# A change to a kernel

A Trainium2 kernel in Tile. Each change is traced through the code before it is run; then its result is given, and at the end why.

## The inputs

From the reference program:

~~~python
D_MODEL = 1024
BATCH = 1
SEQ = 256
DEPTH = 2
GRID_W = 64
CTX_LEN = 256
N_HEADS = 8
N_KV_HEADS = 2
HEAD_DIM = 128
Q_PER_KV = N_HEADS // N_KV_HEADS
ROPE_THETA = 10000.0
Q_BLOCK = 128
GLA_HEADS = 4
GLA_DK = D_MODEL // 2 // GLA_HEADS
GLA_DV = D_MODEL // GLA_HEADS
GLA_RANK = 16
GLA_TAU = 16.0
GLA_CHUNK = 64
CONV_CH = D_MODEL
CONV_WIDTH = 31
D_FF = -(-8 * D_MODEL // (3 * 256)) * 256
ALPHA = (2.0 * DEPTH) ** 0.25
BETA = (8.0 * DEPTH) ** -0.25
NORM_EPS = 1e-6
ATT_Q = N_HEADS * HEAD_DIM
ATT_KV = N_KV_HEADS * HEAD_DIM
GLA_K = GLA_HEADS * GLA_DK
GLA_V = GLA_HEADS * GLA_DV
N_BRANCH = 3
MEM_SPLITS = (ATT_KV, ATT_KV, GLA_K, GLA_V, 2 * GLA_RANK)
REST_SPLITS = (ATT_Q, GLA_K, GLA_V, 2 * CONV_CH, N_BRANCH * D_MODEL)
MEM_COLS = sum(MEM_SPLITS)
IN_COLS = MEM_COLS + sum(REST_SPLITS)
HEAD_DIM_2 = 64
FOX_HEADS = 4
NSA_HEADS = 8
NSA_KV_GROUPS = 2
DIL_HEADS = 4
MIX_WIDTH = (FOX_HEADS + NSA_HEADS + DIL_HEADS) * HEAD_DIM_2
ROPE_THETA_2 = 500000.0
def setup_inputs(seed=0):
    out = dict(first_inputs(seed))
    for name, value in second_inputs(seed + 1).items():
        if name != "x":
            out[name + "_2"] = value
    return out
def setup_inputs(seed=0):
    import zlib
    import numpy as np
    out = dict(_drawn_inputs(seed))
    spreads = {}
    factors = {'ctx': 3.836,
     'c_ctx': 3.323,
     'b_ada': 3.673,
     'q_norm': 39.428,
     'k_norm': 42.207,
     'gla_w_a2': 8.0,
     'gla_b_a': 5.391,
     'gla_norm': 60.843,
     'conv_b_dw': 8.0,
     'conv_ln_g': 31.841,
     'conv_ln_b': 28.435,
     'b_nsa_gate_2': 8.0,
     'cmp_pos_k_2': 4.086,
     'conv_b_2': 4.732}
    for name, (base, spread) in spreads.items():
        noise = np.random.default_rng([zlib.crc32(name.encode()), seed]).standard_normal(out[name].shape)
        drawn = base * np.exp(spread * noise) if base else spread * noise
        out[name] = jnp.asarray(drawn.astype(out[name].dtype))
    for name, factor in factors.items():
        out[name] = (out[name] * factor).astype(out[name].dtype)
    return out
~~~

## The kernel

This version passes the check below. Parts that the changes do not touch are left out, as marked.

~~~python
import math
from contextlib import ExitStack, contextmanager
import numpy as np
import concourse.bass as bass
import concourse.tile as tile
from concourse import mybir
F32 = mybir.dt.float32
F32R = mybir.dt.float32r
BF16 = mybir.dt.bfloat16
I32 = mybir.dt.int32
U8 = mybir.dt.uint8
AF = mybir.ActivationFunctionType
ALU = mybir.AluOpType
AX = mybir.AxisListType.X
PSUM = bass.MemoryType.PSUM
D = 1024
NEG = -1e30
EPS = 1e-6
N_PROJ2 = 2844
NROPE2 = 22
def together(**groups):
    return {t: g for g, tags in groups.items() for t in tags.split()}
SHARE = {
    'com': together(b4='tm bc qT sr x', th='th tg'),
    'mix': together(k2='kg vg kgT qgT mk', ch='a2 ga kw o z', gp='G p'),
    'ff': together(z='z tm'),
    'sec': together(h2='p pt qk zh zl'),
}
# ... lines 29 to 35 stand in the diff
    'mix': dict(k2=5, ch=4, lgh=2, lgl=2, st=4, gp=8, AT=3, qn=3, yc=9, mem=2, rtab=4),
    'ff': dict(z=11, zz=4, fth=4),
    'sec': dict(h2=22, proj=2, s2=4, s1=4, s1b=2, gx=2, lf=3, rp=4, vec2=2),
    'pg': dict(g=4),
    'pt': dict(t=4),
}
class Layout:
    def __init__(self):
        self.tiles, self.at = [], {}
    def add(self, name, w, nk, ncol):
        K, N = w.shape
        rows = []
        for c in range(0, N, ncol):
            row = []
            for k in range(0, K // 128, nk):
                t = w[k * 128:(k + nk) * 128, c:c + ncol]
                t = t.reshape(-1, 128, t.shape[1]).transpose(1, 0, 2)
                full = np.zeros((128, 2048), w.dtype)
                full[:, :t.shape[1] * t.shape[2]] = t.reshape(128, -1)
                row.append(len(self.tiles))
                self.tiles.append(full)
            rows.append(row)
        self.at[name] = rows
# ... lines 59 to 63 left out
    at = np.cumsum([0, 256, 256, 256, 4, 512, 128, 128, 128, 128, 128, 128, 24, 256, 256, 256])
# ... lines 65 to 67 left out
P2 = dict(nq=0, kc=512, ks=640, kw=768, dq=896, dk=1152, fq=1408, fk=1664, vs=1920, vw=2048, vc=2176, fv=2304,
# ... lines 69 to 91 left out
V2 = dict(an=0, fn=8, posk=16, posv=32, cw=48)
def constants():
# ... lines 94 to 114 left out
    at, parts, n = {}, [], 0
    for k, v in c.items():
        v = np.ascontiguousarray(np.broadcast_to(v, (128, v.shape[1])), dtype=np.float32)
        at[k] = (n, v.shape[1])
        parts.append(v)
        n += v.shape[1]
    return np.concatenate(parts, 1), at
LATER = 4000
class Core:
    def __init__(self, tc):
        self.tc, self.nc, self.n = tc, tc.nc, 0
    def tile(self, pool, shape, dt=F32, tag=None, bufs=None):
        self.n += 1
        kind = pool.name.rstrip('0123456789')
        tag = SHARE.get(kind, {}).get(tag, tag)
        n = bufs or BUFS[kind].get(tag, 1)
        return pool.tile(list(shape), dt, name=f"{tag}_{self.n}", tag=tag, bufs=n)
    @contextmanager
    def later(self, n):
        at = self.tc.cur_priority
# ... lines 135 to 137 left out
    def load(self, src, at=0, n=1024):
        raw = self.tile(self.W, [128, 1024], F32, 'raw')
# ... lines 140 to 147 left out
            hi = self.tile(self.W, [128, 1024], F32R, 'hi')
# ... lines 149 to 155 left out
        t.matmul(ps, a[0], b[0], start=first, stop=False)
        t.matmul(ps, a[0], b[1], start=False, stop=False)
        t.matmul(ps, a[1], b[0], start=False, stop=last)
    def gemm_f(self, ps, w, c0, X):
        for k, (hi, lo) in enumerate(w):
            self.mm3(ps, (hi[:, c0:c0 + 128], lo[:, c0:c0 + 128]), X(k), k == 0, k == len(w) - 1)
    def gemm_t(self, pss, X, tiles):
        k0 = 0
        for last, make in [(i == len(tiles) - 1, m) for i, m in enumerate(tiles)]:
            w = make()
            for t, ps in enumerate(pss):
                s = slice(t * 128, t * 128 + 128)
                for k, b in enumerate(w):
# ... lines 169 to 171 left out
    def small(self, fam, n=8):
        return self.tile(self.S, [128, 8], F32, 's_' + fam)[:, :n]
    def rsqrt(self, v, eps, fam, n=1):
        a, b = self.small(fam, n), self.small(fam, n)
        self.nc.vector.tensor_scalar(a, v, eps, None, op0=ALU.add)
        self.nc.gpsimd.tensor_tensor(b, a, self.mhalf[:, :n], op=ALU.pow)
        return b
    def stats(self, chunks, fam):
        st = self.tile(self.S, [128, 2, 6], F32, 'st_' + fam)
        for i, c in enumerate(chunks):
            self.nc.vector.bn_stats(st[:, i], c)
        mv = self.small(fam)
        self.nc.vector.bn_aggr(mv[:, :2], st[:, :len(chunks)])
        return mv
    def square_mean(self, mv, fam):
        m2 = self.small(fam, 1)
        self.nc.vector.scalar_tensor_tensor(m2, mv[:, 0:1], mv[:, 0:1], mv[:, 1:2], op0=ALU.mult, op1=ALU.add)
        return m2
    def halves(self, x):
        return [x[:, :512], x[:, 512:]]
    def pair(self):
        t = self.tile(self.A, [128, 2, 8, 256], F32R, 'b16')
        return t[:, 0], t[:, 1]
    def row_tile(self, r):
        b = self.tile(self.A, [128, D], F32, 'bc')
        self.nc.sync.dma_start(b, r.to_broadcast([128, D]))
        return b
    def split(self, shape, src, tag, scale=None, pool=None):
        pool = pool or self.P
        hi = self.tile(pool, shape, F32R, tag + 'h')
        lo = self.tile(pool, shape, F32R, tag + 'l')
        self.split_to(hi, lo, src, scale)
        return hi, lo
    def split_to(self, hi, lo, src, scale=None):
        if scale is None:
            self.nc.scalar.copy(hi, src)
            self.nc.vector.tensor_sub(lo, src, hi.bitcast(F32))
        else:
            self.nc.scalar.activation(hi, src, AF.Copy, scale=scale)
            self.nc.vector.scalar_tensor_tensor(lo, src, scale, hi.bitcast(F32), op0=ALU.mult, op1=ALU.subtract)
class Second(Core):
    def positions(self, pos):
        nc = self.nc
        pi = self.tile(self.S, [128, 2], I32, 'pi')
        with nc.allow_non_contiguous_dma(reason="256 positions"):
            nc.sync.dma_start(pi, pos.rearrange("o (t p) -> p (o t)", p=128))
        pf = self.tile(self.S, [128, 2], F32, 'pf')
        nc.vector.tensor_copy(pf, pi)
        ang = self.tile(self.S, [128, 2, 8], F32, 'ang')
        for t in range(2):
            nc.vector.tensor_scalar(ang[:, t], self.c('freq'), pf[:, t:t + 1], None, op0=ALU.mult)
        k = self.tile(self.S, [128, 2, 8], F32, 'angk')
        big = 1.5 * 2.0 ** 23
        nc.vector.tensor_scalar(k, ang, 1.0 / (2 * math.pi), big, op0=ALU.mult, op1=ALU.add)
        nc.vector.tensor_scalar(k, k, big, None, op0=ALU.subtract)
        rest = 2 * math.pi
        for bits in (8, 9, 10, 24):
            m, e = math.frexp(rest)
            part = math.ldexp(round(math.ldexp(m, bits)), e - bits)
            rest -= part
            nc.vector.scalar_tensor_tensor(ang, k, -part, ang, op0=ALU.mult, op1=ALU.add)
        lim = 3.1415925
        nc.vector.tensor_scalar(ang, ang, lim, -lim, op0=ALU.min, op1=ALU.max)
        self.cs2 = self.tile(self.S, [128, 2, 2, 8], F32, 'cs2')
        neg = self.tile(self.S, [128, 2, 8], F32, 'angn')
        nc.vector.scalar_tensor_tensor(neg, ang, -1.0, ang, op0=ALU.mult, op1=ALU.max)
        nc.vector.tensor_scalar(neg, neg, -1.0, math.pi / 2, op0=ALU.mult, op1=ALU.add)
        nc.scalar.activation(self.cs2[:, 0], neg, AF.Sin)
        nc.scalar.activation(self.cs2[:, 1], ang, AF.Sin)
    def consts2(self):
        nc = self.nc
        self.identb = self.tile(self.P, [128, 128], BF16, 'identb')
        nc.vector.tensor_copy(self.identb, self.c('ident'))
        self.cmb = []
        for t in range(2):
            b = self.tile(self.P, [128, 512], BF16, f'cmb{t}')
            nc.vector.tensor_copy(b, self.c(f'cm{t}'))
# ... lines 249 to 261 stand in the diff
            for t in range(2):
                for j in range(2):
                    k = kp * 2 + j
                    nc.tensor.transpose(ps[:, j, t * 128:t * 128 + 128], xn[t][:, k * 128:k * 128 + 128], self.ident)
            for j in range(2):
                k = kp * 2 + j
                self.split_to(hi[:, k], lo[:, k], ps[:, j], g[:, k:k + 1])
        return hi, lo
# ... lines 270 to 286 stand in the diff
        nc = self.nc
        src = lambda name, c=0, k=0: W[at[name][c][k]]
        v = self.vec2[l]
        rb = self.tile(self.P, [128, 28], F32, 'rowb')
        nc.sync.dma_start(rb, row[:, 2048:].to_broadcast([128, 28]))
        hT = self.rms_hT(X, v[:, V2['an']:V2['an'] + 8])
        xs = lambda k: (hT[0][:, k], hT[1][:, k])
        pr = [self.tile(self.P, [128, N_PROJ2], F32, 'proj', bufs=2) for _ in range(2)]
        for c in range(6):
            n = 512 if c < 5 else 284
            pss = [self.tile(self.PG, [128, 512], F32, 'g')[:, :n] for _ in range(2)]
            self.gemm_t(pss, xs, [lambda h=h: self.weights(src('in' if c < 5 else 'inr', c if c < 5 else 0, h), 4, n) for h in range(2)])
            for t in range(2):
                nc.scalar.copy(pr[t][:, c * 512:c * 512 + n], pss[t])
        self.rope(pr)
        oT = self.attend(l, pr, v, rb, src)
        xs = lambda k: (oT[0][:, k], oT[1][:, k])
        def out(c):
            ps = [self.tile(self.PG, [128, 512], F32, 'g') for _ in range(2)]
            self.gemm_t(ps, xs, [lambda h=h: self.weights(src('out', c, h), 4, 512) for h in range(2)])
            return ps
        self.add_rms(X, out, row[:, :D])
# ... lines 309 to 311 left out
        for f in range(11):
            cc = []
            for half in range(2):
                w = self.weights(src('up', 2 * f + half), 8, 256)
# ... lines 316 to 319 left out
                for m in range(2):
                    ft = half * 22 + f * 2 + m
                    nc.scalar.activation(c[:, m], ps[:, m], AF.Identity, bias=cw[:, ft, 3:4], scale=cw[:, ft, 2:3])
# ... lines 323 to 325 left out
                cc.append(c)
            t = self.tile(self.P, [128, 2, 256], F32, 's2')
            nc.scalar.activation(t, cc[0], AF.Tanh, scale=0.5)
            nc.vector.scalar_tensor_tensor(t, t, 1.0, cc[0], op0=ALU.add, op1=ALU.mult)
            nc.vector.tensor_mul(t, t, cc[1])
            h, lo = self.split([128, 2, 256], t, 'z', 0.5)
            zh.append(h)
            zl.append(lo)
        zs = lambda k: (zh[k // 2][:, k % 2], zl[k // 2][:, k % 2])
        def down(c):
            ps = [self.tile(self.PG, [128, 512], F32, 'g') for _ in range(2)]
            self.gemm_t(ps, zs, [lambda h=h: self.weights(src('down', c, h), 4 if h < 5 else 2, 512) for h in range(6)])
            return ps
        self.add_rms(X, down, row[:, D:2 * D])
    def rope(self, pr):
        nc = self.nc
        for t in range(2):
# ... lines 343 to 346 left out
            a, b, c, d = [self.tile(self.P, [128, NROPE2, 8], F32, 'rp') for _ in range(4)]
# ... lines 348 to 353 left out
    def softmax(self, ps, nh, nk, rs=None):
        nc = self.nc
        mx = self.small('a', nh)
        nc.vector.reduce_max(mx, ps, axis=AX)
        nc.vector.tensor_scalar(mx, mx, -0.125, None, op0=ALU.mult)
        p = self.tile(self.P, [128, 512], F32, 'p')[:, :nh * nk].rearrange("p (h k) -> p h k", h=nh)
        sm = self.small('a', nh)
        for h in range(nh):
            nc.scalar.activation(p[:, h], ps[:, h], AF.Exp, bias=mx[:, h:h + 1], scale=0.125, accum_out=sm[:, h:h + 1])
        rc = self.small('a', nh)
        nc.vector.reciprocal(rc, sm)
        if rs is not None:
# ... lines 366 to 368 left out
    def transposed(self, blocks, nq=128):
        nc = self.nc
        ps = self.tile(self.PT, [128, 512], F32, 't')
        for i, b in enumerate(blocks):
# ... lines 373 to 381 left out
    def compress(self, pr, v, src):
        nc = self.nc
        out = []
        for t, col in (('k', P2['kc']), ('v', P2['vc'])):
# ... lines 386 to 396 left out
            for l2 in range(2):
                s = slice(l2 * 64, l2 * 64 + 64)
# ... lines 399 to 411 left out
            part = self.tile(self.P, [128, 512], F32, 's2')[:, :256]
            nc.scalar.copy(part, ph)
            pt = self.tile(self.PT, [128, 512], F32, 't')[:, :64].rearrange("p (h n) -> p h n", h=2)
            for h in range(2):
                nc.tensor.matmul(pt[:, h], part[:, h * 128:h * 128 + 128], self.c('i4'), start=True, stop=True)
# ... lines 417 to 422 left out
            nc.scalar.activation(u, u, AF.Tanh, scale=math.sqrt(2.0 / math.pi))
# ... lines 424 to 426 left out
            if t == 'k':
# ... lines 428 to 434 left out
                out.append(kT)
            else:
# ... lines 437 to 448 left out
                out.append(vc)
        return out
    def heads4(self, kind, base, t, pr, qk, crow, hi, lo):
# ... lines 452 to 454 left out
        for par in range(2):
# ... lines 456 to 462 left out
            s = slice(64 * par, 64 * par + 64)
# ... lines 464 to 471 left out
            PS.append(self.softmax(ps, 2, nk))
# ... lines 473 to 475 left out
        for h in range(4):
            s = slice(64 * (h % 2), 64 * (h % 2) + 64)
# ... lines 478 to 480 left out
        ts = slice(t * 128, t * 128 + 128)
        self.split_to(hi[:, base:base + 2, ts], lo[:, base:base + 2, ts], po)
    def attend(self, l, pr, v, rb, src):
# ... lines 484 to 491 left out
        nc.scalar.activation(ga, ga, AF.Tanh, scale=0.5)
        nc.vector.tensor_scalar(ga, ga, 0.5, 0.5, op0=ALU.mult, op1=ALU.add)
        nc.scalar.activation(e, z, AF.Abs)
        nc.scalar.activation(e, e, AF.Exp, scale=-1.0)
        nc.scalar.activation(e, e, AF.Ln, bias=1.0)
        nc.vector.scalar_tensor_tensor(lf, z, 0.0, e, op0=ALU.min, op1=ALU.subtract)
# ... lines 498 to 522 left out
        hi, lo = self.pair()
# ... lines 524 to 528 left out
        for t in range(2):
            nk = 128 * (t + 1)
            sc = self.tile(self.P, [128, 8, 16], F32, 's1')
            for g in range(2):
                s = slice(64 * g, 64 * g + 64)
# ... lines 534 to 537 left out
            mx = self.small('a')
            nc.vector.reduce_max(mx, sc, axis=AX)
            nc.vector.tensor_sub(sc, sc, mx[:, :, None].to_broadcast([128, 8, 16]))
            nc.scalar.activation(sc, sc, AF.Exp, scale=0.125)
            nc.vector.tensor_mul(sc, sc, self.c('cmpm')[:, None, t * 16:t * 16 + 16].to_broadcast([128, 8, 16]))
            sm = self.small('a')
# ... lines 544 to 550 left out
            for w, (kn, gi) in enumerate((('ks', 1), ('kw', 2))):
                for g in range(2):
                    s = slice(64 * g, 64 * g + 64)
                    per = 4 // (t + 1)
                    Ps = []
                    for a in range(t + 1):
# ... lines 557 to 562 left out
                        Ps.append(self.softmax(ps, per, nk, ga[:, t, h0:h0 + per, gi]))
# ... lines 564 to 568 left out
            for g in range(2):
                s = slice(64 * g, 64 * g + 64)
                for w, vn in enumerate(('vs', 'vw')):
# ... lines 572 to 575 left out
            ts = slice(t * 128, t * 128 + 128)
# ... lines 577 to 579 left out
ALPHA = (2.0 * 2) ** 0.25
def lay_first(inp, l):
# ... lines 582 to 584 left out
    k, v, kg, vg, glr, q, qg, r, glu, gates = np.split(w, np.cumsum([256, 256, 512, 1024, 32, 1024, 512, 1024, 2048]), axis=1)
# ... lines 586 to 593 left out
    for i, n in enumerate(('att', 'gla', 'conv')):
        lay.add('g_' + n, gates[:, i * 1024:(i + 1) * 1024], 8, 256)
# ... lines 596 to 604 left out
    row = np.concatenate([inp[n][l] for n in ('ln1_g', 'ln1_b', 'ln2_g', 'ln2_b', 'q_norm', 'k_norm')] + [b[2], b[5]])
# ... lines 606 to 610 left out
V1 = dict(sh1=0, sc1=8, sh2=16, sc2=24, cw=32, cb=280, clg=288, clb=296, gn=304)
R1 = dict(ln1_g=0, ln1_b=1024, ln2_g=2048, ln2_b=3072, q_norm=4096, k_norm=4224, g1=4352, g2=5376)
def constants1():
# ... lines 614 to 618 left out
    half = 64
    inv = np.float32(10000.0) ** (-np.arange(0, half, 2, dtype=np.float32) / np.float32(half))
    ang = np.concatenate([(t // 64).astype(np.float32)[:, None] * inv, (t % 64).astype(np.float32)[:, None] * inv], -1)
    cos, sin = np.cos(ang), np.sin(ang)
    C = np.repeat(cos, 2, axis=1).reshape(2, 128, 128)
    S = (np.repeat(sin, 2, axis=1) * np.tile([-1.0, 1.0], 64)).reshape(2, 128, 128)
    rope = np.stack([C, S]).transpose(0, 2, 1, 3).reshape(2, 128, 256).astype(np.float32)
    at, parts, n = {}, [], 0
    for k, v in c.items():
        v = np.ascontiguousarray(v, dtype=np.float32)
        at[k] = (n, v.shape[1])
        parts.append(v)
# ... lines 631 to 649 left out
    return np.concatenate(parts, 1), at, u.transpose(0, 2, 1, 3).reshape(3, 128, 1024), lm.reshape(128, 896), rope
class First(Core):
    def conditions(self, cc):
        nc = self.nc
        a = self.tile(self.C, [128, 8, 2], F32, 'cc')
        t = self.tile(self.C, [128, 8, 2], F32, 'cct')
        self.cs = self.tile(self.C, [128, 8, 32], F32, 'cs')
        nc.sync.dma_start(a, cc)
        nc.vector.memset(self.cs, 0.0)
        nc.scalar.activation(t, a, AF.Tanh, scale=0.5)
        nc.vector.scalar_tensor_tensor(t, t, 1.0, a, op0=ALU.add, op1=ALU.mult)
        nc.vector.tensor_scalar(self.cs[:, :, 0:2], t, 0.5, None, op0=ALU.mult)
    def ada(self, L, which):
        nc = self.nc
        name = ('sh1', 'sc1', 'g1', 'sh2', 'sc2', 'g2')[which]
        if name[0] == 's':
            col = self.tile(self.C, [128, 8, 2], F32, 'mod')
# ... lines 667 to 672 left out
    def ada_half(self, L, which, name, c, col):
        nc = self.nc
        if True:
# ... lines 676 to 683 left out
            nc.scalar.copy(m, ps)
            if name[0] == 's':
                pc = self.tile(self.PG, [128, 512], F32, 'g')[:, :8].rearrange("p (j s) -> p j s", s=2)
                for j in range(4):
                    nc.tensor.matmul(pc[:, j], m[:, j * 128:j * 128 + 128], self.c1('sel2'), start=True, stop=True)
                b = L.v(name, 8)[:, c * 4:c * 4 + 4, None].to_broadcast([128, 4, 2])
                nc.vector.scalar_tensor_tensor(col[:, c * 4:c * 4 + 4], pc, 1.0 if name[:2] == 'sc' else 0.0, b, op0=ALU.add, op1=ALU.add)
            else:
                p2 = self.tile(self.PG, [128, 512], F32, 'g')[:2]
                nc.tensor.matmul(p2, self.c1('sel2'), m, start=True, stop=True)
                b = self.tile(self.B, [128, 512], F32, 'am')[:2]
                nc.sync.dma_start(b, L.row[:, R1[name] + c * 512:R1[name] + c * 512 + 512].to_broadcast([2, 512]))
                nc.vector.tensor_add(b, p2, b)
                nc.sync.dma_start(self.gates[L.l, which // 3, :, c * 512:c * 512 + 512], b)
    def fill(self, n):
        while n and self.rest:
            try:
                next(self.rest[0])
# ... lines 702 to 712 stand in the diff
    def to_hT(self, xn, s, sh, sc, hi, lo, c0):
        nc = self.nc
        for kp in range(4):
            ps = self.tile(self.PT, [128, 2, 256], F32, 't')
            h = self.tile(self.A, [128, 2, 256], F32, 'th')
            for j in range(2):
                k = kp * 2 + j
                for t in range(2):
                    nc.tensor.transpose(ps[:, j, t * 128:t * 128 + 128], xn[t][:, k * 128:k * 128 + 128], self.ident)
                b, a = sh[:, k, s:s + 1], sc[:, k, s:s + 1]
                if j:
                    nc.vector.tensor_scalar(h[:, j], ps[:, j], a, b, op0=ALU.mult, op1=ALU.add)
                else:
                    nc.scalar.activation(h[:, j], ps[:, j], AF.Identity, bias=b, scale=a)
            a = slice(kp * 2, kp * 2 + 2)
            self.split_to(hi[:, a, c0:c0 + 256], lo[:, a, c0:c0 + 256], h)
    def rows_in(self, src, tag='tm'):
        X = [self.tile(self.A, [128, D], F32, tag) for _ in range(2)]
        for t in range(2):
            self.nc.sync.dma_start(X[t], src[t])
        return X
    def post(self, streams, make, gates, lg, lb):
        nc = self.nc
# ... lines 736 to 756 stand in the diff
        for d in range(2):
            raw = self.load(u[d])
            r = self.tile(self.B, [128, 8, 128], F32R, f'U{d}')
            nc.scalar.copy(r, raw.rearrange("p (l n) -> p l n", l=8))
            self.U.append(r)
        self.us = []
        raw = self.load(u[2])
        for d in range(2):
            r = self.tile(self.B, [128, 128], F32R, f'us{d}')
            nc.scalar.copy(r, raw[:, d * 128:d * 128 + 128])
            self.us.append(r)
        self.one = self.tile(self.B, [128, 2], F32R, 'one')
        nc.scalar.activation(self.one, self.ident[:, 0:2], AF.Identity, bias=1.0, scale=0.0)
    def gla_gates(self, a2, glrT, t):
        nc = self.nc
        ps = self.tile(self.PT, [128, 512], F32, 't')
        nc.tensor.matmul(ps, glrT[:33, t * 128:t * 128 + 128], a2[:33], start=True, stop=True)
        a = self.tile(self.P, [128, 512], F32, 'ga')
        nc.scalar.activation(a, ps, AF.Abs)
        nc.scalar.activation(a, a, AF.Exp, scale=-1.0)
        nc.scalar.activation(a, a, AF.Ln, bias=1.0)
        nc.vector.scalar_tensor_tensor(a, ps, 0.0, a, op0=ALU.min, op1=ALU.subtract)
        return self.split([128, 512], a, 'lg', 1.0 / 16.0)
    def gla_state(self, lg, kg, vg):
        nc = self.nc
        ps = self.tile(self.PT, [128, 512], F32, 't')
        for d in range(2):
            s = slice(d * 256, d * 256 + 256)
            for i in range(2):
                nc.tensor.matmul(ps[:, s], self.us[d], lg[i][:, s], start=i == 0, stop=i == 1)
# ... lines 787 to 790 left out
        for c in range(4):
            for i in range(2):
                nc.tensor.matmul(pt[:, c], lg[i][:, c * 128:c * 128 + 128], self.one, start=i == 0, stop=i == 1)
        tot = self.tile(self.S, [128, 4, 2], F32, 'tot')
        nc.scalar.activation(tot, pt, AF.Exp)
        out = []
        for d in range(2):
# ... lines 798 to 800 left out
            out.append(p)
        return out, tot
    def decayed(self, s0, tot, d, ds):
        nc = self.nc
        s = self.tile(self.P, [128, 2, 256], F32, 'st')
        if s0 is None:
            nc.scalar.copy(s, ds)
        else:
            for h in range(2):
                nc.vector.scalar_tensor_tensor(s[:, h], s0[:, h], tot[:, 2 * d + h, 0:1], ds[:, h], op0=ALU.mult, op1=ALU.add)
        return s
    def gla_tile(self, lg, t, kT, qT, vg, S, L, sr, zg, hp):
        nc = self.nc
        ts = slice(t * 128, t * 128 + 128)
        G = []
        for h in range(2):
            k, q = kT[:, h, ts], qT[:, h, ts]
            gs = []
            for b in range(4):
                ps = self.tile(self.PT, [128, 4, 128], F32, 't')
                first = True
                for lv in (2 * b, 2 * b + 1):
                    for d in range(2):
                        for i in range(2):
                            w = lg[i][:, d * 256 + h * 128:d * 256 + h * 128 + 128]
# ... lines 826 to 846 left out
                gs.append(g)
            G.append(gs)
        AT = self.tile(self.P, [128, 2, 128], F32, 'AT')
        ps = self.tile(self.PT, [128, 512], F32, 't')[:, :256].rearrange("p (h n) -> p h n", h=2)
        for h in range(2):
            nc.tensor.matmul(ps[:, h], kT[:, h, ts], qT[:, h, ts], start=True, stop=True)
        nc.scalar.activation(AT, ps, AF.Copy, scale=2.0)
# ... lines 854 to 863 left out
        for h in range(2):
            terms = [(AT[:, h], vg[:, h * 256:h * 256 + 256])]
            if S[0] is not None:
                terms.append((G[h][3][:, 1], S[0][:, h]))
            if S[1] is not None:
                terms.append((G[h][3][:, 3], S[1][:, h]))
            for i, (a, b) in enumerate(terms):
                nc.tensor.matmul(po[:, h], a, b, start=i == 0, stop=i == len(terms) - 1)
        m2 = self.small('g')
        for h in range(2):
            mv = self.stats([po[:, h]], 'g')
            nc.vector.scalar_tensor_tensor(m2[:, h:h + 1], mv[:, 0:1], mv[:, 0:1], mv[:, 1:2], op0=ALU.mult, op1=ALU.add)
        r = self.rsqrt(m2[:, :2], EPS, 'g', 2)
        o = self.tile(self.P, [128, 512], F32, 'o')
        for h in range(2):
            nc.scalar.activation(o[:, h * 256:h * 256 + 256], po[:, h], AF.Copy, scale=r[:, h:h + 1])
# ... lines 880 to 886 left out
        a = slice(4 * hp, 4 * hp + 4)
        self.split_to(zg[0][:, a, ts], zg[1][:, a, ts], z, 0.5)
    def qk_norm(self, ps, nh, tab, t):
# ... lines 890 to 892 left out
        nc.scalar.activation(sq, v, AF.Square)
        ss = self.small('q', nh)
        nc.vector.reduce_sum(ss, sq, axis=AX)
        nc.vector.tensor_scalar(ss, ss, 1.0 / HD, None, op0=ALU.mult)
        r = self.rsqrt(ss, EPS, 'q', nh)
        xn = self.tile(self.P, [128, 512], F32, 'qn')[:, :nh * 128].rearrange("p (h d) -> p h d", d=128)
        nc.vector.tensor_mul(xn, v, r[:, :, None].to_broadcast([128, nh, 128]))
        if tab[0] == 'g':
            nc.vector.tensor_mul(xn, xn, tab[1][:, None, :].to_broadcast([128, nh, 128]))
            return xn
        TC, TS = tab[1][:, t], tab[2][:, t]
        nc.vector.tensor_mul(sq, xn, TC[:, None, :].to_broadcast([128, nh, 128]))
        b = self.tile(self.P, [128, 512], F32, 'qn')[:, :nh * 128].rearrange("p (h d) -> p h d", d=128)
        for e in range(2):
            nc.vector.tensor_mul(b[:, :, e::2], xn[:, :, 1 - e::2], TS[:, None, e::2].to_broadcast([128, nh, 64]))
        nc.vector.tensor_add(sq, sq, b)
        return sq
    def tables(self, L, rope=None):
        nc = self.nc
        out = []
        for n in ('q_norm', 'k_norm'):
            g = self.tile(self.P, [128, 128], F32, f'g_{n}')
            nc.sync.dma_start(g, L.row[:, R1[n]:R1[n] + 128].to_broadcast([128, 128]))
            if rope is None:
                out.append(('g', g))
                continue
            TC, TS = [self.tile(self.P, [128, 2, 128], F32, 'rtab') for _ in range(2)]
            for i, T in enumerate((TC, TS)):
# ... lines 921 to 924 left out
            out.append(('r', TC, TS))
# ... lines 926 to 929 left out
        ps = self.tile(self.PT, [128, 4, 128], F32, 't')[:, :nh]
# ... lines 931 to 933 left out
    def attention(self, qT, keys, vals, kvh, t, oT):
# ... lines 935 to 937 left out
        for h in range(4):
            ps = self.tile(self.PT, [128, 512], F32, 't')[:, :nk]
            for i, k in enumerate(keys):
                nc.tensor.matmul(ps[:, i * 256:i * 256 + 256], qT[:, h, t * 128:t * 128 + 128], k, start=True, stop=True)
            mx = self.small('a')
# ... lines 943 to 945 left out
            nc.scalar.activation(p, ps, AF.Exp, bias=mx[:, 1:2], scale=HD ** -0.5, accum_out=mx[:, 2:3])
            nc.vector.reciprocal(mx[:, 3:4], mx[:, 2:3])
            nc.vector.tensor_scalar(p, p, mx[:, 3:4], None, op0=ALU.mult)
            Ps.append(p)
# ... lines 950 to 960 left out
        a, ts = slice(4 * kvh, 4 * kvh + 4), slice(t * 128, t * 128 + 128)
# ... lines 962 to 969 left out
    def conv_out(self, L, co, hi, lo):
        nc = self.nc
        xn = []
        for t in range(2):
            pss = []
            for c in range(2):
# ... lines 976 to 978 left out
                pss.append(ps.rearrange("p j n -> p (j n)"))
            n = self.tile(self.A, [128, D], F32, 'tm')
            mv = self.stats(pss, 'c')
            r = self.rsqrt(mv[:, 1:2], 4 * EPS, 'c')
            for c in range(2):
                nc.vector.tensor_scalar(n[:, c * 512:c * 512 + 512], pss[c], mv[:, 0:1], r, op0=ALU.subtract, op1=ALU.mult)
            xn.append(n)
        for kp in range(4):
            ps = self.tile(self.PT, [128, 2, 256], F32, 't')
            u = self.tile(self.P, [128, 2, 256], F32, 'qn')
            th = self.tile(self.P, [128, 2, 256], F32, 'qn')
            for j in range(2):
                k = kp * 2 + j
                for t in range(2):
                    nc.tensor.transpose(ps[:, j, t * 128:t * 128 + 128], xn[t][:, k * 128:k * 128 + 128], self.ident)
                nc.scalar.activation(u[:, j], ps[:, j], AF.Identity, bias=L.v('clb', 8)[:, k:k + 1], scale=L.v('clg', 8)[:, k:k + 1])
            nc.scalar.activation(th, u, AF.Tanh, scale=0.5)
            nc.vector.scalar_tensor_tensor(u, th, 1.0, u, op0=ALU.add, op1=ALU.mult)
            a = slice(kp * 2, kp * 2 + 2)
            self.split_to(hi[:, a], lo[:, a], u, 0.5)
    def merge(self, L, name, z, hX, acc, parts=None):
        nc = self.nc
        tg = {}
        def gate(c):
            ps = self.gemm_f2(L.src('g_' + name, c), hX)
            tg[c] = self.tile(self.A, [128, 2, 256], F32, 'tg')
            nc.scalar.activation(tg[c], ps, AF.Tanh, scale=0.5)
        def out(c):
            ps = self.gemm_f2(L.src('o_' + name, c), lambda k: (z[0][:, k], z[1][:, k]))
            a, t, s = acc[0][:, 2 * c:2 * c + 2], tg.pop(c), slice(2 * c, 2 * c + 2)
# ... lines 1009 to 1013 left out
            if parts:
                self.split_to(parts[0][:, s], parts[1][:, s], a, 0.5)
        for c in range(4):
            gate(c)
        if parts:
            parts = parts[0]()
# ... lines 1020 to 1022 left out
    def gla_inputs(self, L, hp, hX, full):
# ... lines 1024 to 1030 left out
        pss = [self.tile(self.PG, [128, 512], F32, 'g') for _ in range(2)]
        self.gemm_t(pss, hX, [lambda h=h: self.weights(L.src('vg', hp, h), 4, 512) for h in range(2)])
        vg = []
        for t in range(2):
            v = self.tile(self.P, [128, 512], F32, 'vg')
            (nc.scalar.copy if t else nc.vector.tensor_copy)(v, pss[t])
            vg.append(v)
# ... lines 1038 to 1040 left out
        ps = self.tile(self.PT, [128, 2, 256], F32, 't')
# ... lines 1042 to 1045 left out
        ps = self.gemm_f2(L.src('qg', hp), hX)
        qgT = self.tile(self.P, [128, 2, 256], F32, 'qgT')
        nc.scalar.activation(qgT, ps, AF.Copy, scale=HD ** -0.5)
        sr = self.tile(self.A, [128, 4, 256], F32, 'sr')
        for c in range(2):
            ps = self.gemm_f2(L.src('r', 2 * hp + c), hX)
            th = self.tile(self.A, [128, 2, 256], F32, 'th')
            nc.scalar.activation(th, ps, AF.Tanh, scale=0.5)
            nc.vector.scalar_tensor_tensor(sr[:, 2 * c:2 * c + 2], th, 1.0, ps, op0=ALU.add, op1=ALU.mult)
# ... lines 1055 to 1057 left out
        ps = self.tile(self.PG, [128, 2, 256], F32, 'g')
# ... lines 1059 to 1061 left out
    def queries(self, L, kvh, hX, tabs):
        qT = self.tile(self.A, [128, 4, 256], F32, 'qT')
        pss = [self.tile(self.PG, [128, 512], F32, 'g') for _ in range(2)]
# ... lines 1065 to 1069 left out
    def gla_pair(self, L, s, hp, ins, glrT, zg):
# ... lines 1071 to 1074 left out
        lg = [self.gla_gates(a2, glrT, t) for t in range(2)]
        f0 = b0 = None
        if s == 0:
            f0, b0 = [self.tile(self.P, [128, 2, 256], F32, 'st') for _ in range(2)]
            for d, x in enumerate((f0, b0)):
                nc.sync.dma_start(x, self.ends[hp, d])
        ds0, tot0 = self.gla_state(lg[0], kg[:, 0], vg[0])
        f1 = self.decayed(f0, tot0, 0, ds0[0])
        if s == 1:
            keep = self.tile(self.P, [128, 2, 256], F32, 'st')
            nc.vector.tensor_copy(keep, ds0[1])
        ds1, tot1 = self.gla_state(lg[1], kg[:, 1], vg[1])
        b1 = self.decayed(b0, tot1, 1, ds1[1])
        if s == 1:
            end = self.decayed(f1, tot1, 0, ds1[0])
            nc.sync.dma_start(self.ends[hp, 0], end)
            for h in range(2):
                nc.vector.scalar_tensor_tensor(keep[:, h], b1[:, h], tot0[:, 2 + h, 0:1], keep[:, h], op0=ALU.mult, op1=ALU.add)
            nc.sync.dma_start(self.ends[hp, 1], keep)
        if zg is not None:
            for t in range(2):
                self.gla_tile(lg[t], t, *ins[2:4], vg[t], (f1 if t else f0, b0 if t else b1), L, ins[4], zg, hp)
                self.fill(2)
    def mixer(self, L, s, X, full=True, src=None, rope=None, hook=None):
        nc = self.nc
        hi, lo = self.pair()
        xn = []
        for t in range(2):
# ... lines 1103 to 1109 stand in the diff
        if s or src:
            X.clear()
        hX = lambda k: (hi[:, k], lo[:, k])
        tabs = self.tables(L, rope)
        if full:
            ys = []
            for c in range(4):
                ps = self.gemm_f2(L.src('glu', 2 * c + 1), hX)
                th = self.tile(self.A, [128, 2, 256], F32, 'th')
                nc.scalar.activation(th, ps, AF.Tanh, scale=0.5)
                ps = self.gemm_f2(L.src('glu', 2 * c), hX)
                for m in range(2):
                    y = self.tile(self.P, [128, 286], F32, 'yc')
                    nc.gpsimd.memset(y[:, 0:15], 0.0)
                    nc.gpsimd.memset(y[:, 271:286], 0.0)
                    nc.vector.scalar_tensor_tensor(y[:, 15:271], th[:, m], 1.0, ps[:, m], op0=ALU.add, op1=ALU.mult)
                    ys.append(y)
            co = []
            for i, y in enumerate(ys):
                co.append(self.tile(self.P, [128, 286], F32, 'yc')[:, :256])
                self.conv(L, y, co[i], i)
        w = self.weights(L.src('glr'), 8, 32)
        ps = self.tile(self.PG, [128, 512], F32, 'g')[:32, :256]
        for k, (a, b) in enumerate(w):
# ... lines 1134 to 1141 left out
        pss = [self.tile(self.PG, [128, 512], F32, 'g') for _ in range(2)]
# ... lines 1143 to 1154 left out
        qTs.append(self.queries(L, 1, hX, tabs))
# ... lines 1156 to 1160 left out
        if s == 0:
            m = [self.tile(self.P, [128, 2, 256], F32, 'mk') for _ in range(2)]
            for i in range(2):
                nc.sync.dma_start(m[i], self.memory[i])
            keys.append(m[0])
            vals += [m[1][:, t] for t in range(2)]
        for kvh, qT in enumerate(qTs):
            for t in range(2):
                self.attention(qT, [k[:, kvh] for k in keys], [v[:, kvh * 128:kvh * 128 + 128] for v in vals], kvh, t, oT)
        self.merge(L, 'att', oT, hX, acc)
        del oT
        cz = self.pair()
        self.conv_out(L, co, *cz)
        mh = []
        self.merge(L, 'conv', cz, hX, acc, [lambda: mh.append(self.pair()) or mh[0]])
        del cz
        if src is not None:
            X += self.rows_in(src, 'x')
        if hook:
            hook()
        def out(c):
            ps = [self.tile(self.PG, [128, 512], F32, 'g') for _ in range(2)]
# ... lines 1183 to 1189 stand in the diff
        if cn:
            hi, lo = [self.tile(self.A, [128, 8, 512], F32R, 'b16') for _ in range(2)]
        else:
            hi, lo = self.pair()
        if cn:
            self.to_hT(cn, 1, L.sh2, L.sc2, hi, lo, 0)
            cn.clear()
        xn = []
# ... lines 1198 to 1204 stand in the diff
        hX = lambda k: (hi[:, k], lo[:, k])
        banks = lambda e: self.tile(*((self.PT, [128, 512], F32, 't') if e else (self.PG, [128, 512], F32, 'g')))
        zs = []
        for f in range(11):
            pss = []
            for e in range(2):
                w = self.weights(L.src('up', 2 * f + e), 8, 256)
                if T == 256:
                    ps = banks(e)
                    p = [ps[:, :256], ps[:, 256:]]
                    pss.append([ps])
                else:
                    p = [banks(e) for _ in range(2)]
                    pss.append(p)
                for m in range(2):
                    self.gemm_f(p[m], w, m * 128, hX)
            z = self.tile(self.P, [128, 2 * T], F32, 'z')
            for i, (g, u) in enumerate(zip(*pss)):
                zz = z[:, i * 512:i * 512 + 512]
                th = self.tile(self.P, [128, 512], F32, 'fth')
                nc.scalar.activation(th, g, AF.Tanh, scale=0.5)
                nc.vector.scalar_tensor_tensor(th, th, 1.0, g, op0=ALU.add, op1=ALU.mult)
                nc.vector.tensor_mul(zz, th, u)
            zs.append(z)
        streams = [(0, X)]
        if cn is not None:
            C = self.rows_in(src, 'x')
            streams.insert(0, (1, C))
        def down(c):
            ps = [banks(c == 0) for _ in range(T // 128)]
            parts = {}
            def Z(k):
                if k // 2 not in parts:
                    hi, lo = [self.tile(self.P, [128, 2 * T], F32R, 'zz') for _ in range(2)]
                    self.split_to(hi, lo, zs[k // 2], 0.5)
                    parts[k // 2] = hi, lo
                return [a[:, k % 2 * T:(k % 2 + 1) * T] for a in parts[k // 2]]
# ... lines 1242 to 1248 stand in the diff
    def src(self, name, c=0, k=0):
        return self.W[self.at[name][c][k]]
    def r(self, name, n):
        return self.row[:, R1[name]:R1[name] + n]
    def v(self, name, n):
        return self.vec[:, V1[name]:V1[name] + n]
CST1, AT1, UMAT, LMASK, ROPE = constants1()
CST2, AT2 = constants()
LAYOUT = [{}, {}]
def arrays(inp):
    f = lambda n: np.ascontiguousarray(inp[n])
    out = {'x': f('x')[0], 'ctx': f('ctx')[0], 'pos': f('positions_2'), 'cst1': CST1, 'cst2': CST2, 'u': UMAT, 'lm': LMASK, 'rope': ROPE}
    out['cc'] = np.stack([columns(inp['c'][0]), columns(inp['c_ctx'])], -1)
    for l in range(2):
        lay, vec, row, a2 = lay_first(inp, l)
        out.update({f'w1{l}': np.stack(lay.tiles), f'vec1{l}': vec, f'row1{l}': row[None], f'a2{l}': a2})
        LAYOUT[0][l] = lay.at
        lay, vec, row = lay_second(inp, l)
# ... lines 1267 to 1271 left out
def build(tc, I, out):
    nc = tc.nc
    K = Kernel(tc)
    rows = lambda a: [a[t * 128:t * 128 + 128] for t in range(2)]
    left = lambda ends: dict(enumerate(ends))
    with ExitStack() as es:
        pool = lambda e, name, space=None: e.enter_context(tc.tile_pool(name=name, bufs=1, **({'space': space} if space else {})))
        K.W, K.C, K.S, K.A = [pool(es, n) for n in ('wts', 'cst', 'sml', 'com')]
        K.PG, K.PT = [pool(es, n, PSUM) for n in ('pg', 'pt')]
        dram = pool(es, 'dram', bass.MemoryType.DRAM)
        K.mhalf = K.tile(K.C, [128, 8], F32, 'mhalf')
        nc.vector.memset(K.mhalf, -0.5)
        K.gates = K.tile(dram, [2, 2, 2, D], F32, 'gates')
        K.memory = K.tile(dram, [2, 128, 2, 256], F32, 'memory')
        K.ends = K.tile(dram, [2, 2, 128, 2, 256], F32, 'ends')
        ctx1 = K.tile(dram, [256, D], F32, 'ctx1')
        ct = K.tile(K.C, list(CST1.shape), F32, 'cst1')
        nc.sync.dma_start(ct, I['cst1'])
        K.c1 = lambda n: ct[:, AT1[n][0]:AT1[n][0] + AT1[n][1]]
        K.ident = K.c1('ident')
        K.conditions(I['cc'])
        Ls = []
        for l in range(2):
            L = Layer1(l, I[f'w1{l}'], LAYOUT[0][l], I[f'row1{l}'])
            L.a2 = I[f'a2{l}']
            L.vec = K.tile(K.C, [128, I[f'vec1{l}'].shape[1]], F32, 'vec1')
            nc.sync.dma_start(L.vec, I[f'vec1{l}'])
            L.cb2 = K.tile(K.C, [128, 8], F32, 'cb2')
            nc.vector.tensor_scalar(L.cb2, L.v('cb', 8), 2.0, None, op0=ALU.mult)
            Ls.append(L)
        with ExitStack() as e1:
            K.B = pool(e1, 'first')
            K.lm = K.tile(K.B, [128, 896], U8, 'lm')
            K.rest = [K.ada(L, a) for L in Ls for a in range(6)]
            K.pend = {}
            X, C, cn = [], K.rows_in(rows(I['ctx'])), []
            K.fill(4)
            raw = K.load(I['lm'], 0, 896)
            nc.vector.tensor_copy(K.lm, raw[:, :896])
# ... lines 1311 to 1318 stand in the diff
                    ends = K.mixer(L, 1, C, l == 0, rows(I['ctx']) if l == 0 else None)
                    if l == 0:
                        for t, e in enumerate(ends):
                            e()
                            nc.sync.dma_start(rows(ctx1)[t], C[t])
                        C.clear()
                        X += K.rows_in(rows(I['x']))
                        K.pend = left(K.mixer(L, 0, X, True, rows(I['x']), I['rope'], context))
                    else:
                        K.pend = left(K.mixer(L, 0, X, True, None, I['rope']))
                with ExitStack() as e2:
                    K.P = pool(e2, f'ff{l}')
                    if l == 0:
                        C, ec, ends = K.ffn(L, X, cn, rows(ctx1))
                        K.pend = left(ends)
                        for e in ec:
                            e()
                    else:
                        K.pend = left(K.ffn(L, X))
        with ExitStack() as e1:
            K.P = pool(e1, 'sec0')
            K.vec2 = []
            for l in range(2):
                K.vec2.append(K.tile(K.P, list(I[f'vec2{l}'].shape), F32, 'vec2'))
# ... lines 1343 to 1353 left out
def kernel(**inputs):
# ... lines 1355 to 1358 left out
    I = {k[3:-5]: nc.dram_tensor(k, v.shape, mybir.dt.from_np(v.dtype), kind="ExternalInput").ap() for k, v in ins.items()}
    out = nc.dram_tensor("out_0_dram", (256, D), F32, kind="ExternalOutput").ap()
# ... lines 1361 to 1363 left out
    return r.results[0]["out_0_dram"].reshape(1, 256, D)
~~~

## The check

Each version is built for the chip and then run in the instruction-level simulator with its race detector on. The run must end, and the outputs must be finite and agree with the reference within bounds. A version can fail by a data race, a semaphore race, a deadlock, NaN or inf, wrong values, a read of memory that it has not written, or a refusal by the build. The simulator fills memory that was never written with NaN and refuses most reads of bytes that still belong to an earlier tile. Tile gives a tile its slot at its first write; tiles of one tag take their slots in the order in which the code first writes them, while other ready work may be reordered; a deadlock over slots is found when the kernel is built.

## Change 1, to the kernel above

~~~diff
--- before.py
+++ after.py
@@ -29,7 +29,7 @@
 BUFS = {
     'wts': dict(raw=3, hi=3, lo=3),
     'cst': dict(mod=8, vec1=2, cb2=2),
-    'sml': dict(tot=4, **{f'{t}_{f}': n for t, n in (('s', 12), ('st', 3)) for f in 'ngqac'}),
+    'sml': dict(tot=4, **{f'{t}_{f}': n for t, n in (('s', 6), ('st', 2)) for f in 'n0 n1 m0 m1 g q c'.split()}, s_a=12),
     'com': dict(b16=2, b4=6, th=4),
     'dram': {},
     'first': {},
@@ -249,13 +249,19 @@
             self.cmb.append(b)
     def rms_hT(self, X, g):
         nc = self.nc
-        xn = []
+        xn = [self.tile(self.A, [128, D], F32, 'tm') for _ in X]
         for t, x in enumerate(X):
+            fam = f'n{t}'
             self.finish(t)
-            n = self.tile(self.A, [128, D], F32, 'tm')
-            r = self.rsqrt(self.square_mean(self.stats(self.halves(x), 'n'), 'n'), EPS, 'n')
-            nc.scalar.activation(n, x, AF.Copy, scale=r)
-            xn.append(n)
+            ms = self.small(fam, 1)
+            nc.scalar.activation(xn[t], x, AF.Square, scale=D ** -0.5, accum_out=ms)
+            r = self.rsqrt(ms, EPS, fam)
+            for c in range(2):
+                s = slice(c * 512, c * 512 + 512)
+                if t:
+                    nc.vector.tensor_scalar(xn[t][:, s], x[:, s], r, None, op0=ALU.mult)
+                else:
+                    nc.scalar.activation(xn[t][:, s], x[:, s], AF.Copy, scale=r)
         hi, lo = self.pair()
         for kp in range(4):
             ps = self.tile(self.PT, [128, 2, 256], F32, 't')
@@ -270,17 +276,17 @@
     def add_rms(self, X, make, row):
         nc = self.nc
         g = self.row_tile(row)
-        st = [self.tile(self.S, [128, 2, 6], F32, 'st_n') for _ in X]
+        ms = [self.tile(self.S, [128, 2], F32, f'ms{t}') for t in range(2)]
         y = [self.tile(self.A, [128, D], F32, 'tm') for _ in X]
         for c in range(2):
             s = slice(c * 512, c * 512 + 512)
             for t, ps in enumerate(make(c)):
-                nc.vector.bn_stats(st[t][:, c], ps)
+                nc.scalar.activation(y[t][:, s], ps, AF.Square, scale=D ** -0.5, accum_out=ms[t][:, c:c + 1])
                 nc.vector.tensor_mul(y[t][:, s], ps, g[:, s])
+                if c == 0:
+                    nc.vector.tensor_scalar(ms[t][:, 0:1], ms[t][:, 0:1], EPS, None, op0=ALU.add)
         def end(t):
-            mv = self.small('n')
-            nc.vector.bn_aggr(mv[:, :2], st[t])
-            r = self.rsqrt(self.square_mean(mv, 'n'), EPS, 'n')
+            r = self.rsqrt(ms[t][:, 1:2], ms[t][:, 0:1], f'n{t}')
             nc.vector.scalar_tensor_tensor(X[t], y[t], r, X[t], op0=ALU.mult, op1=ALU.add)
         self.pend = {t: (lambda t=t: end(t)) for t in range(2)}
     def layer(self, l, X, W, at, vec, row):
@@ -702,11 +708,20 @@
                 n -= 1
             except StopIteration:
                 self.rest.pop(0)
-    def ln(self, out, x, eps, fam='n'):
+    def ln(self, out, x, eps, t, fam='n'):
+        nc = self.nc
+        fam += str(t)
         mv = self.stats(self.halves(x), fam)
-        r, b = self.rsqrt(mv[:, 1:2], eps, fam), self.small(fam, 1)
-        self.nc.vector.scalar_tensor_tensor(b, mv[:, 0:1], -1.0, r, op0=ALU.mult, op1=ALU.mult)
-        self.nc.scalar.activation(out, x, AF.Identity, bias=b, scale=r)
+        r = self.rsqrt(mv[:, 1:2], eps, fam)
+        if t == 0:
+            b = self.small(fam, 1)
+            nc.vector.scalar_tensor_tensor(b, mv[:, 0:1], -1.0, r, op0=ALU.mult, op1=ALU.mult)
+        for c in range(2):
+            s = slice(c * 512, c * 512 + 512)
+            if t:
+                nc.vector.tensor_scalar(out[:, s], x[:, s], mv[:, 0:1], r, op0=ALU.subtract, op1=ALU.mult)
+            else:
+                nc.scalar.activation(out[:, s], x[:, s], AF.Identity, bias=b, scale=r)
     def finish(self, t):
         if t in self.pend:
             self.pend.pop(t)()
@@ -736,21 +751,32 @@
         X = [x for _, xs in streams for x in xs]
         gB = [self.row_tile(gates[st:st + 1]) for st, _ in streams]
         sts = [self.tile(self.S, [128, 2, 6], F32, 'pst', 4) for _ in X]
-        for c in range(2):
-            s = slice(c * 512, c * 512 + 512)
-            for i, (x, ps) in enumerate(zip(X, make(c))):
-                t = self.tile(self.A, [128, 512], F32, 'th')
-                nc.vector.tensor_mul(t, ps, gB[i // 2][:, s])
-                nc.vector.scalar_tensor_tensor(x[:, s], x[:, s], ALPHA, t, op0=ALU.mult, op1=ALU.add)
-                nc.vector.bn_stats(sts[i][:, c], x[:, s])
-        g, b = self.row_tile(lg), self.row_tile(lb)
-        def end(x, st):
-            mv = self.small('n')
-            nc.vector.bn_aggr(mv[:, :2], st)
-            r = self.rsqrt(mv[:, 1:2], EPS, 'n')
-            nc.vector.scalar_tensor_tensor(x, x, mv[:, 0:1], g, op0=ALU.subtract, op1=ALU.mult)
-            nc.vector.scalar_tensor_tensor(x, x, r, b, op0=ALU.mult, op1=ALU.add)
-        return [lambda x=x, st=st: end(x, st) for x, st in zip(X, sts)]
+        g, b = [], []
+        def part(i, c, ps):
+            s, x = slice(c * 512, c * 512 + 512), X[i]
+            t = self.tile(self.A, [128, 512], F32, 'th')
+            nc.vector.tensor_mul(t, ps, gB[i // 2][:, s])
+            nc.vector.scalar_tensor_tensor(x[:, s], x[:, s], ALPHA, t, op0=ALU.mult, op1=ALU.add)
+            nc.vector.bn_stats(sts[i][:, c], x[:, s])
+        for i, ps in enumerate(make(0)):
+            part(i, 0, ps)
+        parts = {i: (lambda i=i, ps=ps: part(i, 1, ps)) for i, ps in enumerate(make(1))}
+        def rest(i):
+            if i in parts:
+                parts.pop(i)()
+            if not g:
+                g.append(self.row_tile(lg))
+                b.append(self.row_tile(lb))
+        def end(i):
+            rest(i)
+            x, fam = X[i], f'm{i % 2}'
+            mv = self.small(fam)
+            nc.vector.bn_aggr(mv[:, :2], sts[i])
+            r = self.rsqrt(mv[:, 1:2], EPS, fam)
+            nc.vector.scalar_tensor_tensor(x, x, mv[:, 0:1], g[0], op0=ALU.subtract, op1=ALU.mult)
+            nc.vector.scalar_tensor_tensor(x, x, r, b[0], op0=ALU.mult, op1=ALU.add)
+        n = len(X)
+        return [[(lambda f=f, i=i: f(i)) for i in range(n)] for f in (rest, end)]
     def gla_consts(self, u):
         nc = self.nc
         self.U = []
@@ -1103,7 +1129,7 @@
             if s == 0:
                 self.finish(t)
             n = X[t] if s or src else self.tile(self.A, [128, D], F32, 'tm')
-            self.ln(n, X[t], EPS)
+            self.ln(n, X[t], EPS, t)
             xn.append(n)
         self.to_hT(xn, s, L.sh1, L.sc1, hi, lo, 0)
         del xn, n
@@ -1183,7 +1209,7 @@
             self.gemm_t(ps, lambda k: (mh[0][0][:, k], mh[0][1][:, k]),
                         [lambda h=h: self.weights(L.src('out', c, h), 4, 512) for h in range(2)])
             return ps
-        return self.post([(s, X)], out, self.gates[L.l, 0], L.r('ln1_g', D), L.r('ln1_b', D))
+        return self.post([(s, X)], out, self.gates[L.l, 0], L.r('ln1_g', D), L.r('ln1_b', D))[1]
     def ffn(self, L, X, cn=None, src=None):
         nc = self.nc
         T = 512 if cn else 256
@@ -1198,7 +1224,7 @@
         for t in range(2):
             self.finish(t)
             n = self.tile(self.P, [128, D], F32, 'tm')
-            self.ln(n, X[t], EPS)
+            self.ln(n, X[t], EPS, t)
             xn.append(n)
         self.to_hT(xn, 0, L.sh2, L.sc2, hi, lo, T - 256)
         del xn, n
@@ -1242,7 +1268,9 @@
             self.gemm_t(ps, Z, [lambda h=h: self.weights(L.src('down', c, h), 4 if h < 5 else 2, 512) for h in range(6)])
             return ps
         ends = self.post(streams, down, self.gates[L.l, 1], L.r('ln2_g', D), L.r('ln2_b', D))
-        return (C, ends[:2], ends[2:]) if cn is not None else ends
+        if cn is None:
+            return ends[1]
+        return C, ends[1][:2] + ends[0][2:], ends[1][2:]
 class Layer1:
     def __init__(self, l, W, at, row):
         self.l, self.W, self.at, self.row = l, W, at, row
@@ -1311,8 +1339,8 @@
             K.gla_consts(I['u'])
             def context():
                 cn.extend(K.rows_in(rows(ctx1)))
-                for c in cn:
-                    K.ln(c, c, EPS)
+                for t, c in enumerate(cn):
+                    K.ln(c, c, EPS, t)
             for l, L in enumerate(Ls):
                 with ExitStack() as e2:
                     K.P = pool(e2, f'mix{l}')
~~~

### Trace

1. Hunks in diff order.
- `BUFS['sml']`: families become `n0 n1 m0 m1 g q c` with 6 `s_` and 2 `st_` slots each; `s_a` stays at 12.
- `rms_hT`: both `tm` handles are made first; Square with `accum_out` replaces bn_stats; the scaling runs in halves on ScalarE or VectorE.
- `add_rms`: new tags `ms0`, `ms1` ([128,2], one slot each); Square into `y` before the product; `rsqrt` gets an AP as eps.
- `ln`: new parameter `t`, halves, VectorE for t=1.
- `post`: the second half's drain from PSUM is deferred into `rest(i)`/`end(i)`; `g` and `b` rows are loaded lazily; two lists are returned.
- `mixer` passes `t` and returns `[1]`; `ffn` passes `t` and returns `ends[1]`, or `C, ends[1][:2] + ends[0][2:], ends[1][2:]`; `context` passes `t`.

2. Slot counts. `gla_tile` takes `m2`, two `mv`, and `a`, `b` from `rsqrt`: 5 of 6 `s_g`. `qk_norm` takes `ss`, `a`, `b`: 3 of 6. `conv_out` takes 3 per t. `ln` takes 4 (t=0) or 3. `end` takes 3 of `m0` or `m1`. `st_g` with 2 slots: each `st` is dead after its bn_aggr. A leftover family `'n'` would fall to one slot by `.get(tag, 1)`; every printed `'n'` call was changed, and `compress` is partly left out, so nothing can be said there. Space: the `s_`/`st_` tags in use shrink, and `ms` adds two small tiles.

3. `rms_hT` values. `AF.Square, scale=D ** -0.5, accum_out=ms` gives the sum of (x/32)^2, the mean square, which equals the old mean^2 + var. `softmax` already uses `accum_out` onto an unwritten tile, so the old content is not added. The Trainium skill's ScalarE pages state func(scale*in + bias), with the accumulator summing results along the free dim. `xn[t]` is fully written by Square and then overwritten from `x`, both halves 0:512 and 512:1024.

4. Does making both `xn` handles before `finish(0)` disturb the `b4` order? The slot comes at the first write. For the first layer of Second, `finish(0)` writes the `g` and `b` rows, then Square writes `xn[0]`. Holders are X 2, gB 1, g, b, xn[0] = 6. `xn[1]` needs a seventh, after `finish(1)` has run part(1), the last reader of gB. A slot is free by then. Inside the second stack: X 2, row g 1, y 2, xn[0] = 6, with the row and y[0] already dead. No shortage.

5. `add_rms`. c=0: Square writes `y[:, 0:512]` and `ms[:,0:1]`, then the product overwrites `y`, and EPS is added to `ms[:,0:1]`. c=1: `ms[:,1:2]`. `end` computes ms1 + (ms0 + EPS), then pow -0.5. The eps operand is a [128,1] fp32 SBUF pointer scalar starting in the same quadrant as its input, hence legal. ScalarE and VectorE both read bank `ps`; the same-bank tracker and the overwrite of `y` order them. `ms0` has one slot: is the previous `end(0)` issued before the next `add_rms`? `self.rms_hT(X, ...)` opens `layer` and calls `finish`; its call at the feed-forward half falls in omitted lines, but the old `pend` overwriting needed it as well for correct results.

6. `ln`. For t=1: (x - mean)*r, two fp32 pointer scalars. For t=0: x*r - mean*r. In-place use (`n = X[t]`, and `K.ln(c, c, EPS, t)`) is safe: stats read the whole row before either half is written, and the halves are disjoint. `b` is only defined and only read at t=0.

7. `post`, PSUM. `make(0)` is drained by `part(i, 0, ps)`; `make(1)` is fully built by the dict comprehension, so its matmuls are issued while its banks stay held. Mixer: `out(1)` holds 2 of 4 `g` banks. Context, l=0: `for t, e in enumerate(ends): e()` drains each before its own `nc.sync.dma_start(rows(ctx1)[t], C[t])`. Main stream: `ffn` starts with `to_hT(cn...)`, which uses PT, then `finish(t)` drains before the `up` loop takes PG banks. 

8. Long ffn, T=512. `down(0)` takes `banks(True)`: 4 PT. `down(1)` takes `banks(False)`: all 4 PG. Would mixer l=1, s=1 (which does not call `finish`) starve for PG? The returned `ec` is `ends[1][:2] + ends[0][2:]`: end(0), end(1), rest(2), rest(3), run by `for e in ec: e()` before that mixer. All 4 parts are popped, so all PG banks are free. Later end(2), end(3) find `i in parts` false and `g` filled. The bindings `f=f, i=i` and `i=i, ps=ps` are by default value.

9. `b4` slots in that ffn: X 2, C 2, gB 2 = 6, full. Old code drained all parts and then loaded `g`, `b`. Now end(0) runs part(0,1) and requests `g` before part 1 is traced. Could this lock? `g` needs a slot: gB[0] is last read by part(1), gB[1] by parts 2 and 3. Those parts need a `th` slot (4, short-lived), their finished PSUM banks, and X[i]; none needs `g`, `b` or a new `b4` tile. The end(0) instructions that read `g` are not ready, and ready VectorE work may go ahead of them. So part(1) runs, gB[0] is released, `g` lands; parts 2 and 3 run, gB[1] is released, `b` lands. No cycle in the dependencies, but it does need the scheduler to move later work forward.

10. Does the closure `part`, which keeps the gB handles alive, block the release? The old `post` asked for `g` and `b` while local `gB`, X and C were alive (8 handles, 6 slots) and was built, so a release follows the accesses, not the Python lifetime.

11. Short ffn (l=1): `down(1)` holds 2 PG banks past the close of the `ff` and `first` pools. PSUM and `self.A` stay open, `part` uses only `self.A` and PSUM, and rows come from DRAM. Second's `rms_hT` drains them before its first `g` tile; the setup at lines 1343 to 1353 is left out, and 2 banks stay free for it.

12. Order of streams: `down` puts C's ps at indices 0, 1 and X's at 2, 3, matching `streams.insert(0, (1, C))` and the slices. In `mixer` l=0, s=0, X 2, cn 2, gB 1 make 5; cn is read by `to_hT` before `finish(0)` loads `g`, `b`, so slots exist.

13. Weighing. Values, operands and PSUM holding all close. The riskiest new access is the `g`/`b` row load with six `b4` slots held in the long ffn; it is closed by `part` needing only `th`, so gB can drain first. If that reordering failed, a deadlock would be met at build. The forecast is a pass.

Verdict before the run: it passes the check (chance of passing: 76 in 100).

### Result

The version passed the check.

## Why change 1 passed

A near version deadlocked:

~~~text
DeadlockException: Deadlock detected!
Tile b4_2172_12701 (needed by I-12702, InstDMACopy from kernel.py::197) is waiting for a slot of tag 'b4' of pool 'com' (bufs=6); all of that tag's slots are held by b4_1746_10116, b4_1747_10117, b4_2040_11911, b4_2041_11912, b4_2043_11917, b4_2171_12699.
Tile hi_2218_12905 (needed by I-12907, InstTensorCopy from kernel.py::150) is waiting for a slot of tag 'hi' of pool 'wts' (bufs=3); all of that tag's slots are held by hi_2203_12806, hi_2208_12840, hi_2211_12846.
[cut]
~~~

From that version to this one:

~~~diff
--- before.py
+++ after.py
@@ -1136,7 +1136,4 @@
         if s or src:
             X.clear()
-        for f in self.half:
-            f()
-        self.half = []
         hX = lambda k: (hi[:, k], lo[:, k])
         tabs = self.tables(L, rope)
@@ -1274,6 +1271,5 @@
         if cn is None:
             return ends[1]
-        self.half = ends[0][2:]
-        return C, ends[1][:2], ends[1][2:]
+        return C, ends[1][:2] + ends[0][2:], ends[1][2:]
 class Layer1:
     def __init__(self, l, W, at, row):
@@ -1336,5 +1332,5 @@
             K.lm = K.tile(K.B, [128, 896], U8, 'lm')
             K.rest = [K.ada(L, a) for L in Ls for a in range(6)]
-            K.pend, K.half = {}, []
+            K.pend = {}
             X, C, cn = [], K.rows_in(rows(I['ctx'])), []
             K.fill(4)
~~~

The fragile place is the end of the long `ffn`, where `X`, `C` and both `gB` rows fill the six `b4` slots. `g` can take the slot of `gB[0]` once C's parts have run. `b` then needs the slot of `gB[1]`, whose last readers are `part(2)` and `part(3)`. Each of these parts first writes a `th` tile.

`return C, ends[1][:2] + ends[0][2:], ends[1][2:]` makes `for e in ec: e()` trace rest(2) and rest(3) before the next mixer. Their `th` tiles therefore precede those of `to_hT`, and no `th` tile ahead of them waits for `b`.

The near version kept them in `self.half` and ran them after `to_hT`. The deciding rule, given with the check, is that tiles of one tag are first written in code order. `b` waited for `gB[1]`, which waited for the parts' `th` tiles. Those came after the `th` tiles of `to_hT`, whose input comes from `ln` of C, and C's `end` needs `b`. That closes the cycle.

The message fits: `b4_2172` waits for a slot while `b4_2043` and `b4_2171` hold two of the six, likely `gB[1]` and `g`. The other four are likely X and C, and `b4_2042`, likely `gB[0]`, is already gone. The message does not name the `th` link; it follows from the code. The `hi` wait is likely a consequence.

On a chip. No chip run of this version is shown, and a pass in the simulator leaves that open.

The trace in hindsight. The forecast was right. Steps 8 and 9 decided it: `ec` runs rest(2) and rest(3) before the mixer, and the parts need neither `g` nor `b`. Step 9 treated `th` only as "4, short-lived"; it did not ask which `th` tiles come first in code order, and the near version broke exactly there. Step 8 credited the placement of `ends[0][2:]` only with freeing PG banks.

Step 11 is false in "`part` uses only `self.A` and PSUM": `bn_stats` also writes `sts[i]`, from `self.S`, which stays open as well. Step 9's doubt over moving later work forward is settled by the pass. Steps 2, 5 and 11 touched left-out lines.

To carry over. When the draining of PSUM is deferred past other code, list every tag the deferred part first writes, here `th`, and check that no earlier tile of that tag in code order depends on a slot that the deferred part must release.
